# A change to a kernel

A Trainium2 kernel in Tile for eight cores. Each change is traced through the code before it is run; then its result is given, and at the end why.

## The inputs

From the reference program:

~~~python
D_MODEL = 1024
BATCH = 1
SEQ = 2048
DEPTH = 2
GRID_W = 64
CTX_LEN = 256
N_MIXERS = 2
N_A = (DEPTH + 1) // 2
N_B = DEPTH // 2
N_HEADS = 8
NOPE_DIM = 128
ROPE_DIM = 64
V_DIM = 128
Q_LORA = 384
KV_LORA = 256
ATTN_W = N_HEADS * V_DIM
MLA_IN = Q_LORA + KV_LORA + ROPE_DIM + ATTN_W
ROPE_BASE = 10000.0
Q_BLOCK = 128
CONV_W = D_MODEL
CONV_K = 31
CONV_PAD = CONV_K // 2
EPS = 1e-6
kernel_name = "hybrid_mla_conformer_prefix_dit"
_drawn_inputs = setup_float32
def setup_float32(seed: int = 0) -> dict:
    key = jax.random.key(0)
    ks = iter(jax.random.split(key, 32))
    f32 = jnp.float32
    def nrm(shape, scale):
        return jax.random.normal(next(ks), shape, f32) * scale
    d = D_MODEL
    return {
        "x": nrm((BATCH, SEQ, d), 1.0),
        "c": nrm((BATCH, d), 1.0),
        "ctx": nrm((BATCH, CTX_LEN, d), 1.0),
        "c_ctx": nrm((d,), 1.0),
        "w_mod": nrm((DEPTH, d, 3 * d), 0.3 * d ** -0.5),
        "b_mod": nrm((DEPTH, 3 * d), 0.01),
        "g_pre": 1.0 + nrm((DEPTH, d), 0.02),
        "g_post": 1.0 + nrm((DEPTH, d), 0.02),
        "mla_w_in": nrm((N_A, d, MLA_IN), d ** -0.5),
        "mla_g_q": 1.0 + nrm((N_A, Q_LORA), 0.02),
        "mla_w_uq": nrm((N_A, Q_LORA, N_HEADS * (NOPE_DIM + ROPE_DIM)), Q_LORA ** -0.5),
        "mla_g_kv": 1.0 + nrm((N_A, KV_LORA), 0.02),
        "mla_w_ukv": nrm((N_A, KV_LORA, N_HEADS * (NOPE_DIM + V_DIM)), KV_LORA ** -0.5),
        "mla_w_o": nrm((N_A, ATTN_W, d), ATTN_W ** -0.5),
        "cv_w_in": nrm((N_B, d, 3 * CONV_W), d ** -0.5),
        "cv_w_dw": nrm((N_B, CONV_K, 1, CONV_W), CONV_K ** -0.5),
        "cv_b_dw": nrm((N_B, CONV_W), 0.01),
        "cv_g_ln": 1.0 + nrm((N_B, CONV_W), 0.02),
        "cv_b_ln": nrm((N_B, CONV_W), 0.01),
        "cv_w_o": nrm((N_B, CONV_W, d), CONV_W ** -0.5),
    }
def setup_float32(seed=0):
    import zlib
    import numpy as np
    out = dict(_drawn_inputs(seed))
    spreads = {}
    factors = {'ctx': 5.01,
     'c_ctx': 3.106,
     'b_mod': 3.262,
     'g_pre': 8.0,
     'g_post': 8.0,
     'mla_g_q': 8.0,
     'mla_g_kv': 8.0,
     'cv_b_dw': 46.778,
     'cv_g_ln': 35.909,
     'cv_b_ln': 64.0}
    for name, (base, spread) in spreads.items():
        noise = np.random.default_rng([zlib.crc32(name.encode()), seed]).standard_normal(out[name].shape)
        drawn = base * np.exp(spread * noise) if base else spread * noise
        out[name] = __import__('jax').numpy.asarray(drawn.astype(out[name].dtype))
    for name, factor in factors.items():
        out[name] = (out[name] * factor).astype(out[name].dtype)
    return out
def setup_inputs():
    return {k: jnp.asarray(v).astype(jnp.bfloat16) for k, v in setup_float32(0).items()}
~~~

## The kernel

This version passes the check below. Parts that the changes do not touch are left out, as marked.

~~~python
import math
import numpy as np
import concourse.bass as bass
from concourse import mybir
from concourse.libnrt import PhysicalAddress
from concourse.replica_groups import get_dma_mask_from_physical, logical_to_physical_core_id
ACT = mybir.ActivationFunctionType
ALU = mybir.AluOpType
AX = mybir.AxisListType
BF = mybir.dt.bfloat16
F16 = mybir.dt.float16
F32 = mybir.dt.float32
CORES = ("core_a", "core_b", "hbm")
GROUPS = [list(range(8))]
EPS = 1e-6
NT = 320
def input_shard_spec():
    return {
        "ctx": (None, CORES, None),
        "w_mod": (None, None, CORES),
        "b_mod": (None, CORES),
        "mla_w_uq": (None, None, CORES),
        "mla_w_ukv": (None, None, CORES),
    }
def phys_of(logical, node):
    return PhysicalAddress.from_phys(logical_to_physical_core_id(logical, node), node_id=node)
def _rope_tables():
    half = 32
    freqs = (1.0 / (10000.0 ** (np.arange(0, half, 2, dtype=np.float32) / half))).astype(np.float32)
    t = np.arange(2048)
    rows = (t // 64).astype(np.float32)
    cols = (t % 64).astype(np.float32)
    ar = rows[None, :] * freqs[:, None]
    ac = cols[None, :] * freqs[:, None]
    cos = np.concatenate([np.cos(ar), np.cos(ar), np.cos(ac), np.cos(ac)], 0)
    sin = np.concatenate([-np.sin(ar), np.sin(ar), -np.sin(ac), np.sin(ac)], 0)
    return np.concatenate([cos, sin], 0).astype(np.float16)
def kernel(tc, ins, outs):
# ... lines 39 to 56 left out
    u_dram = nc.dram_tensor("u_scratch", [1024, 288], F16, kind="Internal")
    wd_dram = nc.dram_tensor("wd_scratch", [1024, 32], BF, kind="Internal")
    pool_cm = tc.sbuf_pool(name="sb", bufs=1)
    psum_cm = tc.psum_pool(name="ps", bufs=1)
    with pool_cm as sb, psum_cm as ps:
        cur = [0]
        def alloc(shape, dt, name, at=None):
            n = mybir.dt.size(dt)
            for s in shape[1:]:
                n *= s
            n = (n + 31) // 32 * 32
            if at is None:
                off = cur[0]
                cur[0] += n
            else:
                off = at[0]
                at[0] += n
            return sb.tile(shape, dt, name=name, offset=off)
        banks = [ps.tile([128, 512], F32, name=f"bank{i}") for i in range(8)]
        ident = alloc([128, 128], F16, "ident")
        identb = alloc([128, 128], BF, "identb")
        ones = alloc([128, 128], BF, "ones")
        emat = alloc([128, 128], F16, "emat")
        i32m = alloc([128, 32], F16, "i32m")
        maskt = alloc([128, 32], F16, "maskt")
        eps = alloc([128, 1], F32, "eps")
        vecs = alloc([128, 56], F32, "vecs")
        mall0 = alloc([128, 8, 6], F32, "mall0")
# ... lines 85 to 88 left out
        gp1 = alloc([1, 1024], BF, "gp1")
        gg1bc = alloc([128, 1024], F16, "gg1bc")
        xT = alloc([128, 8, NT], BF, "xT")
        sg = alloc([128, 8, 288], F16, "sg")
        wo = alloc([128, 8, 1024], BF, "wo")
        cwo = alloc([128, 8, 1024], BF, "cwo")
        r_x = [cur[0] - 16384]
        xin2 = alloc([128, 3, 1024], BF, "xin2", r_x)
        wc = alloc([128, 256, 32], F16, "wc")
        osend = alloc([128, 8, 288], F16, "osend")
        ot = alloc([128, 8, 288], F16, "ot")
        small = alloc([128, 64], F32, "small")
        sxx = alloc([128, 288], F32, "sxx")
        r1 = [cur[0]]
        win = alloc([128, 8, 704], BF, "win", r1)
        wm0 = alloc([128, 8, 384], BF, "wm0", r1)
        wm1 = alloc([128, 8, 384], BF, "wm1", r1)
        wkr = alloc([128, 8, 128], BF, "wkr", r1)
        r1b = [cur[0]]
        cwin = alloc([128, 8, 2048], BF, "cwin", r1b)
        r1g = [max(r1[0], r1b[0])]
        r1h = [r1g[0]]
        wing = alloc([128, 8, 1024], BF, "wing", r1g)
        cwing = alloc([128, 8, 1024], BF, "cwing", r1h)
        r1_end = r1g[0]
        r2_start = r1_end
        r2 = [r2_start]
        kvall = alloc([128, 3, 8, 288], F16, "kvall", r2)
        cqall = alloc([128, 3, 8, 256], F16, "cqall", r2)
# ... lines 118 to 141 left out
        on = [alloc([128, 128], F16, f"on{i}", r2b) for i in range(2)]
        mx = [alloc([128, 8], F32, f"mx{i}", r2b) for i in range(4)]
        r2a = [max(r2f[0], r2b[0])]
        uq = alloc([128, 3, 256], BF, "uq", r2a)
        ukv = alloc([128, 2, 256], BF, "ukv", r2a)
# ... lines 147 to 150 left out
        tq = alloc([128, 2048], F16, "tq", r2a)
        r2c = [r2_start]
        og = alloc([128, 8, 288], F16, "og", r2c)
        yg = alloc([128, 8, 288], F16, "yg", r2c)
        ysq = alloc([128, 4, 288], BF, "ysq", r2c)
        yg2 = alloc([128, 4, 288], BF, "yg2", r2c)
        xy = alloc([128, 4, 288], BF, "xy", r2c)
        x1 = alloc([128, 8, 288], F16, "x1", r2c)
        h1 = alloc([128, 8, 288], F16, "h1", r2c)
        rsy = alloc([128, 288], F16, "rsy", r2c)
        rs1 = alloc([128, 288], F16, "rs1", r2c)
        lny = alloc([128, 288], F32, "lny", r2c)
        s1t = alloc([128, 288], F32, "s1t", r2c)
        x1tok = alloc([128, 2, 1024], F16, "x1tok", r2c)
        usb = alloc([128, 8, 288], F16, "usb", r2c)
        usig = alloc([128, 2, 288], F16, "usig", r2c)
        ush = alloc([128, 3, 4, 264], F16, "ush", r2c)
        gs = alloc([128, 8, 256], F16, "gs", r2c)
        cT = alloc([128, 8, 256], F16, "cT", r2c)
        csq = alloc([128, 8, 256], BF, "csq", r2c)
        mu = alloc([128, 256], F32, "mu", r2c)
        mu16 = alloc([128, 256], F16, "mu16", r2c)
        var = alloc([128, 256], F32, "var", r2c)
        rl = alloc([128, 256], F16, "rl", r2c)
        z = alloc([128, 8, 256], F16, "z", r2c)
        dg = alloc([128, 8, 128], BF, "dg", r2c)
        yf = alloc([128, 2, 1024], F16, "yf", r2c)
        outsb = alloc([128, 2, 1024], BF, "outsb", r2c)
        r2d = [r1[0] * 0 + cur[0]]
        every = [alloc([128, 8, 1024], BF, f"every{t}", r2d) for t in range(2)]
        E_ = mybir.EngineType
        order_cm = tc.manual_schedule(engines={E_.PE, E_.DVE, E_.Activation, E_.SP, E_.Pool})
        with order_cm:
            pid = nc.sync.partition_id()
            xd = ins["x"][0]
            nc.scalar.preload_act_table_set("silu_and_others")
            nc.sync.dma_start(out=xin[:, 0, :], in_=xd[bass.ds(pid * 256, 128), :])
            nc.sync.dma_start(out=xin[:, 1, :], in_=xd[bass.ds(pid * 256 + 128, 128), :])
            nc.scalar.dma_start(out=cvec[:, 0, :], in_=ins["c"][0].rearrange("(p k) -> p k", p=128))
            nc.scalar.dma_start(out=cvec[:, 1, :], in_=ins["c_ctx"].rearrange("(p k) -> p k", p=128))
            nc.scalar.dma_start(out=xin[32:64, 2, :], in_=ins["ctx"][0])
            nc.sync.dma_start(out=xin[0:16, 2, :], in_=xd[bass.ds((pid * 256 + 2032) % 2048, 16), :])
            nc.sync.dma_start(out=xin[16:32, 2, :], in_=xd[bass.ds((pid * 256 + 256) % 2048, 16), :])
            nc.sync.dma_start(out=wm0[:], in_=ins["w_mod"][0].rearrange("(p k) n -> p k n", p=128))
            nc.scalar.dma_start(out=ident[:], in_=eye_d[:, :])
            nc.gpsimd.dma_start(out=vrow[0:8, :], in_=ins["g_pre"][0].rearrange("(k n) -> k n", n=128))
            nc.gpsimd.dma_start(out=bmt[:], in_=ins["b_mod"][:, :].unsqueeze(0))
            for i, ap in enumerate([ins["g_pre"][1], ins["g_post"][0], ins["cv_b_dw"][0], ins["cv_g_ln"][0], ins["cv_b_ln"][0]]):
                nc.gpsimd.dma_start(out=vrow[8 * i + 8:8 * i + 16, :], in_=ap.rearrange("(k n) -> k n", n=128))
            nc.gpsimd.dma_start(out=vrow[48:51, :], in_=ins["mla_g_q"][0].rearrange("(k n) -> k n", n=128))
            nc.gpsimd.dma_start(out=vrow[51:53, :], in_=ins["mla_g_kv"][0].rearrange("(k n) -> k n", n=128))
            nc.vector.memset(ones[:], 1.0)
            nc.vector.memset(eps[:], EPS)
            nc.vector.memset(small[:, 0:3], 1024.0)
            nc.vector.memset(v[:, :, 128:129], 1.0)
            nc.vector.memset(wdT[:], 0.0)
            nc.vector.memset(osend[:, 0, 0:16], 0.0)
            nc.vector.memset(osend[:, 7, 16:32], 0.0)
            w = ins["mla_w_in"][0].rearrange("(k p) n -> p k n", p=128)
            nc.sync.dma_start(out=win[:, 0:4, :], in_=w[:, 0:4, 0:704])
            nc.sync.dma_start(out=tk[:], in_=tk_d[bass.ds(pid, 1), :, :].rearrange("o p n -> p (o n)"))
            nc.sync.dma_start(out=emat[:], in_=e_d[:, :])
            nc.scalar.activation(csil[:].rearrange("p k s -> p s k"), cvec[:], ACT.Silu)
            nc.scalar.preload_act_table_set("natural_log_exp_and_others")
            mps = banks[7]
            def modulation(l, wm, ns):
                for i in range(3):
                    o = mps[:, i * 2:i * 2 + ns]
                    for k in range(8):
                        nc.tensor.matmul(o, lhsT=wm[:, k, 128 * i:128 * i + 128], rhs=csil[:, k, 0:ns], start=k == 0, stop=False)
                    nc.tensor.matmul(o, lhsT=bmt[0:1, l, 128 * i:128 * i + 128], rhs=ones[0:1, 0:ns], start=False, stop=True)
            def gather(dst, src, pattern):
                with tc.collective(replica_groups=GROUPS, shared_outs=[dst], sems=1) as cc:
                    (recv,) = cc.sems
                    inc = cc.remote_dma_broadcast_einops(dst, src, remote_sem=recv, repeat=pattern)
                    cc.wait_inc(recv, inc, acquire=[dst])
            def rstd(out, src, tmp, n):
                nc.scalar.activation(tmp, src, ACT.Ln, bias=eps[0:tmp.shape[0], :], scale=1.0 / n)
                nc.scalar.activation(out, tmp, ACT.Exp, scale=-0.5)
            nc.scalar.activation(xn[:, 0, :].bitcast(BF), xin[:, 0, :], ACT.Square, accum_out=small[:, 0:1])
            nc.vector.tensor_copy(identb[:], ident[:])
            nc.vector.tensor_tensor_reduce(xn[:, 1, :].bitcast(BF), xin[:, 1, :], xin[:, 1, :], 1.0, 0.0, ALU.mult, ALU.add, small[:, 1:2])
            nc.scalar.activation(xn[0:64, 2, :].bitcast(BF), xin[0:64, 2, :], ACT.Square, accum_out=small[0:64, 2:3])
            rstd(small[:, 8:11], small[:, 0:3], small[:, 4:7], 1024)
            modulation(0, wm0, 2)
            nc.vector.tensor_copy(msend0[:], mps[:, 0:6])
            for t in range(3):
                np_ = 128 if t < 2 else 64
                nc.vector.tensor_scalar(xn[0:np_, t, :], xin[0:np_, t, :], small[0:np_, 8 + t:9 + t], None, op0=ALU.mult)
            gather(mall0[:], msend0[:], "R p f -> S p R f")
            nc.gpsimd.memset(win[0:1, 4, 0:1], 0.0)
# ... lines 242 to 269 left out
            def rotate(eng, wt, s0, d0):
                src = wt[:, :, s0:s0 + 64].rearrange("p k (a b i) -> p k a b i", a=2, b=2)
                dst = wt[:, :, d0:d0 + 64].rearrange("p k (a b i) -> p k a b i", a=2, b=2)
                return src, dst
# ... lines 274 to 306 left out
            def gate_mm(m):
                gp = banks[4 + m % 4][:, 0:288]
                for k in range(8):
                    nc.tensor.matmul(gp, lhsT=wing[:, k, 128 * m:128 * m + 128], rhs=h[:, k, 0:288], start=k == 0, stop=k == 7)
                return gp
            def gate_act(m):
                nc.scalar.activation(sg[:, m, :], banks[4 + m % 4][:, 0:288], ACT.Silu)
# ... lines 314 to 338 left out
            SC = 1.0 / math.sqrt(192.0)
# ... lines 340 to 355 left out
            def queries(i, bks):
                c0 = 512 * i
                for c in range(3):
                    nc.tensor.matmul(bks[0][:], lhsT=uq[:, c, 0:128], rhs=cq_f[:, c, c0:c0 + 512], start=c == 0, stop=c == 2)
                nc.scalar.activation(qn[:, c0:c0 + 512], bks[0][:], ACT.Copy, scale=SC)
                for c in range(3):
                    nc.tensor.matmul(bks[1][:], lhsT=uq[:, c, 128:256], rhs=cq_f[:, c, c0:c0 + 512], start=c == 0, stop=c == 2)
                nc.vector.tensor_tensor(qr[:, c0:c0 + 512], bks[1][:], tq[:, c0:c0 + 512], op=ALU.mult)
# ... lines 364 to 370 left out
            def chunk(i, j, use):
                c0, n = kchunks[j]
                bk = banks[ring[0] % 7]
                ring[0] += 1
                use.append(bk)
                qs = slice(128 * i, 128 * i + 128)
                nc.tensor.matmul(bk[:, 0:n], lhsT=qn[:, qs], rhs=kn[:, c0:c0 + n], start=True, stop=False)
                nc.tensor.matmul(bk[:, 0:n], lhsT=qr[:, qs], rhs=kr[:, c0:c0 + n], start=False, stop=True)
                nc.vector.reduce_max(mx[i % 4][:, j:j + 1], bk[:, 0:n], axis=AX.X)
            def values(i, c_lo, c_hi):
                pt = ptr[i % 3]
                for c in range(c_lo, c_hi):
                    nc.tensor.matmul(obank[:, 0:129], lhsT=pt[:, c, :], rhs=v[:, c, :], start=c == 0, stop=c == 17)
                if c_hi == 18:
                    m = mx[i % 4]
                    m = mx[i % 4]
                    nc.vector.reciprocal(m[:, 6:7], obank[:, 128:129])
                    nc.vector.tensor_scalar(on[i % 2][:], obank[:, 0:128], m[:, 6:7], None, op0=ALU.mult)
            def turn(t, otp=otp):
                nc.tensor.transpose(otp, on[t % 2][:], ident[:])
                r, o = t // 2, 32 + 128 * (t % 2)
                nc.vector.tensor_copy(osend[:, r, o:o + 128], otp)
                if t % 2 == 1 and r < 7:
                    nc.gpsimd.tensor_copy(osend[:, r + 1, 0:16], osend[:, r, 272:288])
                if t % 2 == 0 and r > 0:
                    nc.gpsimd.tensor_copy(osend[:, r - 1, 16:32], osend[:, r, 32:48])
# ... lines 397 to 412 left out
            def softmax(i, use):
                p = pt_[i % 2]
                for (c0, n), bk in zip(kchunks, use):
                    nc.scalar.activation(p[:, c0:c0 + n], bk[:, 0:n], ACT.Exp, bias=mx[i % 4][:, 5:6])
                if i < 15:
                    nc.sync.dma_start_transpose(out=ptr[i % 3][:], in_=p[:])
                    nc.sync.dma_start(out=cwin[:, i // 2, 1024 * (i % 2):1024 * (i % 2) + 1024], in_=cw[:, i // 2, 1024 * (i % 2):1024 * (i % 2) + 1024])
                    if i % 2 == 1:
                        nc.sync.dma_start(out=wo[:, i // 2, :], in_=wow[:, i // 2, :])
            def ring_pair():
                ring[0] += 2
                return [banks[(ring[0] - 2) % 7], banks[(ring[0] - 1) % 7]]
# ... lines 425 to 450 left out
            nc.sync.dma_start(out=wo[:, 7, :], in_=wow[:, 7, :])
            nc.sync.dma_start(out=xin2[:, 0:2, :], in_=xd[bass.ds(pid * 256, 256), :].rearrange("(t p) n -> p t n", p=128))
            nc.sync.dma_start(out=xin2[0:16, 2, :], in_=xd[bass.ds((pid * 256 + 2032) % 2048, 16), :])
            nc.sync.dma_start(out=xin2[16:32, 2, :], in_=xd[bass.ds((pid * 256 + 256) % 2048, 16), :])
            def flip(j):
                c0, n = kchunks[j]
                bk = banks[ring[0] % 7][:].bitcast(F16)
                ring[0] += 1
                for c in range(n // 128):
                    nc.tensor.transpose(bk[:, 128 * c:128 * c + 128], pt_[1][:, c0 + 128 * c:c0 + 128 * c + 128], ident[:])
                nc.vector.tensor_copy(ptr[15 % 3][:, c0 // 128:(c0 + n) // 128, :], bk[:, 0:n].rearrange("p (c q) -> p c q", q=128))
            def gate_late(m):
                gp = banks[ring[0] % 7][:, 0:288]
                ring[0] += 1
                for k in range(8):
                    nc.tensor.matmul(gp, lhsT=wing[:, k, 128 * m:128 * m + 128], rhs=h[:, k, 0:288], start=k == 0, stop=k == 7)
                nc.scalar.activation(sg[:, m, :], gp, ACT.Silu)
            def values_late(t, bk):
                for c in range(18):
                    nc.tensor.matmul(bk[:, 0:129], lhsT=ptr[t % 3][:, c, :], rhs=v[:, c, :], start=c == 0, stop=c == 17)
                m = mx[t % 4]
                nc.vector.reciprocal(m[:, 6:7], bk[:, 128:129])
                nc.vector.tensor_scalar(on[t % 2][:], bk[:, 0:128], m[:, 6:7], None, op0=ALU.mult)
            gate_late(4)
            values(13, 0, 18)
            flip(0)
            flip(1)
            turn(13)
            gate_late(5)
            flip(2)
            flip(3)
            flip(4)
            late = ring_pair()
            values_late(15, late[0])
            values_late(14, late[1])
            turn(15)
            turn(14, late[0][:].bitcast(F16)[:, 512:640])
            gate_late(6)
            gate_late(7)
            nc.scalar.preload_act_table_set("natural_log_exp_and_others")
            for t in range(3):
                np_ = 128 if t < 2 else 32
                xb = banks[t][:].bitcast(BF)
                for k in range(8):
                    nc.tensor.transpose(xb[:, k * np_:(k + 1) * np_], xin2[0:np_, t, 128 * k:128 * k + 128], identb[0:np_, 0:np_])
                pv = xb[:, 0:8 * np_].rearrange("p (k n) -> p k n", k=8)
                if t < 2:
                    nc.vector.tensor_copy(xT[:, :, 32 + 128 * t:160 + 128 * t], pv)
                else:
                    nc.vector.tensor_copy(xT[:, :, 0:32], pv)
            with tc.collective(replica_groups=GROUPS, shared_outs=[ot[:], mall1[:]], sems=2) as cc:
                ra, rb = cc.sems
                ia = cc.remote_dma_broadcast_einops(ot[:], osend[:], remote_sem=ra, rearrange="R p S f -> S p R f")
                ib = cc.remote_dma_broadcast_einops(mall1[:], msend1[:], remote_sem=rb, repeat="R p f -> S p R f")
                cc.wait_inc(ra, ia, acquire=[ot[:]])
                cc.wait_inc(rb, ib, acquire=[mall1[:]])
            nc.gpsimd.memset(cwing[0:1, 0, 0:1], 0.0)
            nc.gpsimd.memset(cwo[0:1, 0, 0:1], 0.0)
            nc.sync.dma_start(out=cwing[:], in_=cw[:, :, 2048:3072])
            nc.sync.dma_start(out=cwo[:], in_=ins["cv_w_o"][0].rearrange("(k p) n -> p k n", p=128))
            for k in range(8):
                nc.vector.tensor_tensor(og[:, k, :], ot[:, k, :], sg[:, k, :], op=ALU.mult)
            sy, sxy, syy = (banks[i][:, 0:288] for i in (5, 6, 7))
            sq8 = pt_[0][:].bitcast(BF).rearrange("p (k n) -> p k n", k=8)
            def y_mm(ms, k):
                for m in ms:
                    nc.tensor.matmul(banks[m % 4][:, 0:288], lhsT=wo[:, k, 128 * m:128 * m + 128], rhs=og[:, k, :], start=k == 0, stop=k == 7)
            def y_out(m):
                yp = banks[m % 4][:, 0:288]
                nc.scalar.activation(ysq[:, m % 4, :], yp, ACT.Square)
                nc.vector.tensor_scalar(yg[:, m, :], yp, gg0[:, m:m + 1], None, op0=ALU.mult)
                nc.scalar.activation(yg2[:, m % 4, :], yg[:, m, :], ACT.Square)
                nc.vector.tensor_tensor(xy[:, m % 4, :], yg[:, m, :], xT[:, m, 0:288], op=ALU.mult)
            def y_sum(m):
                for o, t in ((sy, ysq), (sxy, xy), (syy, yg2)):
                    nc.tensor.matmul(o, lhsT=ones[:], rhs=t[:, m % 4, :], start=m == 0, stop=m == 7)
# ... lines 527 to 554 left out
            def yr_step(k):
                nc.vector.tensor_tensor(yg[:, k:k + 2, :], yg[:, k:k + 2, :], rsy[:].unsqueeze(1).to_broadcast([128, 2, 288]), op=ALU.mult)
            def x1_step(k):
                nc.vector.tensor_tensor(x1[:, k:k + 2, :], yg[:, k:k + 2, :], xT[:, k:k + 2, 0:288], op=ALU.add)
            def og_step(k):
                nc.vector.tensor_tensor(og[:, k, :], x1[:, k, :], rs1[:], op=ALU.mult)
            nc.vector.tensor_tensor(s1t[:], syy, rsy[:], op=ALU.mult)
            yr_step(0)
            nc.vector.scalar_tensor_tensor(s1t[:], sxy, 2.0, s1t[:], op0=ALU.mult, op1=ALU.add)
            nc.vector.tensor_tensor(s1t[:], s1t[:], rsy[:], op=ALU.mult)
            nc.vector.tensor_tensor(s1t[:], s1t[:], sxx[:], op=ALU.add)
            nc.vector.tensor_scalar(s1t[:], s1t[:], 0.0, None, op0=ALU.max)
            x1_step(0)
            yr_step(2)
# ... lines 569 to 571 left out
            x1_step(4)
            rstd(rs1[:], s1t[:], lny[:], 1024)
            nc.scalar.preload_act_table_set("silu_and_others")
            og_step(0)
            og_step(1)
            x1_step(6)
            for k in range(8):
                if k < 3:
                    nc.vector.tensor_scalar(h1[:, k, :], og[:, k, :], a1[:, k:k + 1], m1c[:, k:k + 1], op0=ALU.mult, op1=ALU.add)
                else:
                    nc.scalar.activation(h1[:, k, :], og[:, k, :], ACT.Identity, bias=m1c[:, k:k + 1], scale=a1[:, k:k + 1])
                if k < 6:
                    og_step(k + 2)
            def ba_mm(m, k):
                nc.tensor.matmul(banks[2 * (m % 2)][:, 0:288], lhsT=cwin[:, k, 1024 + 128 * m:1152 + 128 * m], rhs=h1[:, k, :], start=k == 0, stop=k == 7)
                nc.tensor.matmul(banks[2 * (m % 2) + 1][:, 0:288], lhsT=cwin[:, k, 128 * m:128 * m + 128], rhs=h1[:, k, :], start=k == 0, stop=k == 7)
            def ba_out(m):
                b1 = banks[2 * (m % 2)][:, 0:288]
                b0 = banks[2 * (m % 2) + 1][:, 0:288]
                th = usig[:, m % 2, :]
                nc.scalar.activation(th, b1, ACT.Tanh, scale=0.5)
                nc.vector.scalar_tensor_tensor(usb[:, m, 16:272], th[:, 32:288], 1.0, b0[:, 32:288], op0=ALU.add, op1=ALU.mult)
                nc.vector.scalar_tensor_tensor(usb[:, m, 0:16], th[:, 0:16], 1.0, b0[:, 0:16], op0=ALU.add, op1=ALU.mult)
                nc.vector.scalar_tensor_tensor(usb[:, m, 272:288], th[:, 16:32], 1.0, b0[:, 16:32], op0=ALU.add, op1=ALU.mult)
                ends = usb[:, m, :].rearrange("p (a b) -> p a b", b=16)[:, 0:18:17, :]
                nc.vector.tensor_tensor(ends, ends, maskt[:].rearrange("p (a b) -> p a b", b=16), op=ALU.mult)
                dr = u_dram[128 * m:128 * m + 128, :]
                nc.sync.dma_start(out=dr, in_=usb[:, m, :])
                for s in range(4):
                    nc.sync.dma_start(out=ush[32 * s:32 * s + 32, m % 3, :, 0:263], in_=dr.rearrange("(g c) n -> c g n", c=32)[:, :, 8 * s + 1:8 * s + 264])
            def conv(m):
                cp = banks[4][:, 0:256]
                for j in range(8):
                    for g in range(4):
                        nc.tensor.matmul(cp[32 * g:32 * g + 32, :], lhsT=wc[:, (m * 4 + g) * 8 + j, :], rhs=ush[:, m % 3, g, j:j + 256], start=j == 0, stop=j == 7, tile_position=(0, 32 * g))
                nc.scalar.activation(cT[:, m, :], cp, ACT.Identity, bias=B_DW[:, m:m + 1])
                nc.scalar.activation(csq[:, m, :], cp, ACT.Square, bias=B_DW[:, m:m + 1])
            def ln_sum(m):
                nc.tensor.matmul(banks[6][:, 0:256], lhsT=ones[:], rhs=cT[:, m, :], start=m == 0, stop=m == 7)
                nc.tensor.matmul(banks[7][:, 0:256], lhsT=ones[:], rhs=csq[:, m, :], start=m == 0, stop=m == 7)
            def g_mm(m):
                b2 = banks[m % 4][:, 0:256]
                for k in range(8):
                    nc.tensor.matmul(b2, lhsT=cwing[:, k, 128 * m:128 * m + 128], rhs=h1[:, k, 32:288], start=k == 0, stop=k == 7)
            def g_out(m):
                nc.scalar.activation(gs[:, m, :], banks[m % 4][:, 0:256], ACT.Silu)
            for k in range(8):
                ba_mm(0, k)
                ba_mm(1, k)
            ba_out(0)
            ba_out(1)
            for k in range(8):
                nc.tensor.matmul(banks[6 + k // 4][:, 128 * (k % 4):128 * (k % 4) + 128], lhsT=ones[:], rhs=dg[:, k, :], start=True, stop=True)
            for i in range(2):
                nc.tensor.matmul(banks[4 + i][:], lhsT=ones[0:1, :], rhs=gp1[0:1, 512 * i:512 * i + 512], start=True, stop=True)
                nc.scalar.copy(gg1bc[:, 512 * i:512 * i + 512], banks[6 + i][:])
            for i in range(2):
                nc.vector.tensor_tensor(gg1bc[:, 512 * i:512 * i + 512], banks[4 + i][:], gg1bc[:, 512 * i:512 * i + 512], op=ALU.mult)
            for t in range(2):
                tp = banks[5][:].bitcast(F16)
                for k in range(8):
                    nc.tensor.transpose(tp[:, 128 * k:128 * k + 128], x1[:, k, 32 + 128 * t:160 + 128 * t], ident[:])
                nc.vector.tensor_copy(x1tok[:, t, :], tp)
            for m in range(2, 8):
                for k in range(8):
                    ba_mm(m, k)
                ba_out(m)
                conv(m - 2)
                if m >= 3:
                    ln_sum(m - 3)
            g_mm(0)
            g_mm(1)
            g_out(0)
            g_out(1)
            ln_sum(5)
            conv(6)
            g_mm(2)
            g_mm(3)
            g_out(2)
            g_out(3)
            ln_sum(6)
            nc.scalar.preload_act_table_set("natural_log_exp_and_others")
            conv(7)
            g_mm(4)
            ln_sum(7)
            for m in range(5, 8):
                g_mm(m)
            nc.vector.tensor_scalar(mu[:], banks[6][:, 0:256], 1.0 / 1024, None, op0=ALU.mult)
            nc.vector.tensor_tensor(var[:], mu[:], mu[:], op=ALU.mult)
            nc.vector.scalar_tensor_tensor(var[:], banks[7][:, 0:256], 1.0 / 1024, var[:], op0=ALU.mult, op1=ALU.subtract)
            nc.vector.tensor_scalar(var[:], var[:], 0.0, None, op0=ALU.max)
            nc.scalar.activation(var[:], var[:], ACT.Ln, bias=eps[:])
            nc.scalar.activation(rl[:], var[:], ACT.Exp, scale=-0.5)
            nc.vector.tensor_copy(mu16[:], mu[:])
            for m in range(8):
                nc.vector.tensor_tensor(cT[:, m, :], cT[:, m, :], mu16[:], op=ALU.subtract)
            for m in range(4, 8):
                g_out(m)
            for m in range(8):
                nc.vector.tensor_tensor(cT[:, m, :], cT[:, m, :], rl[:], op=ALU.mult)
                nc.scalar.activation(z[:, m, :], cT[:, m, :], ACT.Silu, bias=B_LN[:, m:m + 1], scale=G_LN[:, m:m + 1])
                if m >= 1:
                    nc.vector.tensor_tensor(z[:, m - 1, :], z[:, m - 1, :], gs[:, m - 1, :], op=ALU.mult)
            nc.vector.tensor_tensor(z[:, 7, :], z[:, 7, :], gs[:, 7, :], op=ALU.mult)
            nc.scalar.preload_act_table_set("natural_log_exp_and_others")
            for t in range(2):
                for k in range(8):
                    for i in range(2):
                        nc.tensor.matmul(banks[4 + 2 * t + i][:], lhsT=z[:, k, 128 * t:128 * t + 128], rhs=cwo[:, k, 512 * i:512 * i + 512], start=k == 0, stop=k == 7)
            P2P = mybir.EngineType.Pool
            with tc.collective(replica_groups=GROUPS, shared_outs=[every[0][:], every[1][:]], sems=2) as cc:
                for t in range(2):
                    st = small[:, 16 + 8 * t:24 + 8 * t]
                    for i in range(2):
                        nc.scalar.activation(yf[:, t, 512 * i:512 * i + 512].bitcast(BF), banks[4 + 2 * t + i][:], ACT.Square, accum_out=st[:, i:i + 1])
                    nc.vector.tensor_tensor(st[:, 2:3], st[:, 0:1], st[:, 1:2], op=ALU.add)
                    rstd(st[:, 3:4], st[:, 2:3], st[:, 4:5], 1024)
                    for i in range(2):
                        sl = slice(512 * i, 512 * i + 512)
                        nc.vector.scalar_tensor_tensor(yf[:, t, sl], banks[4 + 2 * t + i][:], st[:, 3:4], gg1bc[:, sl], op0=ALU.mult, op1=ALU.mult)
                        nc.vector.tensor_tensor(outsb[:, t, sl], yf[:, t, sl], x1tok[:, t, sl], op=ALU.add)
                    for arm in tc.SwitchCoreId([P2P], n=128):
                        rank = arm.logical % 8
                        root = phys_of(arm.logical - rank, arm.node_id_4)
                        cc.remote_dma(
                            every[t][:, rank, :],
                            outsb[:, t, :],
                            remote_sem=cc.sems[t],
                            pid=root.pnc,
                            routing_id=root.rid,
                            dma_engine_mask=get_dma_mask_from_physical(arm.pa.phys, root.phys),
                        )
                        if rank == 0:
                            total = 0
                            for r in range(8):
                                total += bin(get_dma_mask_from_physical(phys_of(arm.logical + r, arm.node_id_4).phys, root.phys)).count("1")
                            cc.wait_inc(cc.sems[t], total, acquire=[every[t][:]])
                    with tc.If(pid == 0):
                        nc.sync.dma_start(out=outs[0][0].rearrange("(r t p) f -> p r t f", p=128, t=2)[:, :, t, :], in_=every[t][:])
~~~

## The check

Each version is built for the chip and then run in the instruction-level simulator with its race detector on. The run must end, and the outputs must be finite and agree with the reference within bounds. A version can fail by a data race, a semaphore race, a deadlock, NaN or inf, wrong values, a read of memory that it has not written, or a refusal by the build. The simulator fills memory that was never written with NaN and refuses most reads of bytes that still belong to an earlier tile. Tile gives a tile its slot at its first write; tiles of one tag take their slots in the order in which the code first writes them, while other ready work may be reordered; a deadlock over slots is found when the kernel is built.

## Change 1, to the kernel above

~~~diff
--- before.py
+++ after.py
@@ -99,6 +99,7 @@
         ot = alloc([128, 8, 288], F16, "ot")
         small = alloc([128, 64], F32, "small")
         sxx = alloc([128, 288], F32, "sxx")
+        mhalf = alloc([128, 1], F32, "mhalf")
         r1 = [cur[0]]
         win = alloc([128, 8, 704], BF, "win", r1)
         wm0 = alloc([128, 8, 384], BF, "wm0", r1)
@@ -164,20 +165,21 @@
         x1tok = alloc([128, 2, 1024], F16, "x1tok", r2c)
         usb = alloc([128, 8, 288], F16, "usb", r2c)
         usig = alloc([128, 2, 288], F16, "usig", r2c)
-        ush = alloc([128, 3, 4, 264], F16, "ush", r2c)
-        gs = alloc([128, 8, 256], F16, "gs", r2c)
-        cT = alloc([128, 8, 256], F16, "cT", r2c)
-        csq = alloc([128, 8, 256], BF, "csq", r2c)
-        mu = alloc([128, 256], F32, "mu", r2c)
-        mu16 = alloc([128, 256], F16, "mu16", r2c)
-        var = alloc([128, 256], F32, "var", r2c)
-        rl = alloc([128, 256], F16, "rl", r2c)
-        z = alloc([128, 8, 256], F16, "z", r2c)
+        ush = alloc([128, 8, 4, 264], F16, "ush", r2c)
+        gs = [alloc([128, 8, 128], F16, f"gs{b}", r2c) for b in range(2)]
+        cT = [alloc([128, 8, 128], F16, f"cT{b}", r2c) for b in range(2)]
+        csq = [alloc([128, 8, 128], BF, f"csq{b}", r2c) for b in range(2)]
+        mu16 = [alloc([128, 128], F16, f"mu{b}", r2c) for b in range(2)]
+        rl = [alloc([128, 128], F16, f"rl{b}", r2c) for b in range(2)]
+        lst = [alloc([128, 8], F32, f"lst{b}", r2c) for b in range(2)]
+        dgl = [alloc([128, 2, 128], F16, f"dgl{b}", r2c) for b in range(2)]
+        z = [alloc([128, 8, 128], F16, f"z{b}", r2c) for b in range(2)]
         dg = alloc([128, 8, 128], BF, "dg", r2c)
-        yf = alloc([128, 2, 1024], F16, "yf", r2c)
-        outsb = alloc([128, 2, 1024], BF, "outsb", r2c)
-        r2d = [r1[0] * 0 + cur[0]]
-        every = [alloc([128, 8, 1024], BF, f"every{t}", r2d) for t in range(2)]
+        yf = alloc([128, 2, 1024], F32, "yf", [r2_start])
+        pieces = [(0, 0, 512), (0, 512, 512)] + [(1, 256 * i, 256) for i in range(4)]
+        outsb = [alloc([128, n], BF, f"outsb{q}", r2c) for q, (t, c0, n) in enumerate(pieces)]
+        r2d = [cur[0]]
+        every = [alloc([128, 8, n], BF, f"every{q}", r2d) for q, (t, c0, n) in enumerate(pieces)]
         E_ = mybir.EngineType
         order_cm = tc.manual_schedule(engines={E_.PE, E_.DVE, E_.Activation, E_.SP, E_.Pool})
         with order_cm:
@@ -201,6 +203,7 @@
             nc.gpsimd.dma_start(out=vrow[51:53, :], in_=ins["mla_g_kv"][0].rearrange("(k n) -> k n", n=128))
             nc.vector.memset(ones[:], 1.0)
             nc.vector.memset(eps[:], EPS)
+            nc.gpsimd.memset(mhalf[:], -0.5)
             nc.vector.memset(small[:, 0:3], 1024.0)
             nc.vector.memset(v[:, :, 128:129], 1.0)
             nc.vector.memset(wdT[:], 0.0)
@@ -476,7 +479,6 @@
             flip(0)
             flip(1)
             turn(13)
-            gate_late(5)
             flip(2)
             flip(3)
             flip(4)
@@ -485,6 +487,7 @@
             values_late(14, late[1])
             turn(15)
             turn(14, late[0][:].bitcast(F16)[:, 512:640])
+            gate_late(5)
             gate_late(6)
             gate_late(7)
             nc.scalar.preload_act_table_set("natural_log_exp_and_others")
@@ -596,25 +599,52 @@
                 ends = usb[:, m, :].rearrange("p (a b) -> p a b", b=16)[:, 0:18:17, :]
                 nc.vector.tensor_tensor(ends, ends, maskt[:].rearrange("p (a b) -> p a b", b=16), op=ALU.mult)
                 dr = u_dram[128 * m:128 * m + 128, :]
-                nc.sync.dma_start(out=dr, in_=usb[:, m, :])
+                nc.gpsimd.dma_start(out=dr, in_=usb[:, m, :])
                 for s in range(4):
-                    nc.sync.dma_start(out=ush[32 * s:32 * s + 32, m % 3, :, 0:263], in_=dr.rearrange("(g c) n -> c g n", c=32)[:, :, 8 * s + 1:8 * s + 264])
-            def conv(m):
-                cp = banks[4][:, 0:256]
+                    nc.sync.dma_start(out=ush[32 * s:32 * s + 32, m, :, 0:263], in_=dr.rearrange("(g c) n -> c g n", c=32)[:, :, 8 * s + 1:8 * s + 264])
+            cring = [0]
+            def conv(m, b):
+                cp = banks[4 + cring[0] % 2][:, 0:128]
+                cring[0] += 1
                 for j in range(8):
                     for g in range(4):
-                        nc.tensor.matmul(cp[32 * g:32 * g + 32, :], lhsT=wc[:, (m * 4 + g) * 8 + j, :], rhs=ush[:, m % 3, g, j:j + 256], start=j == 0, stop=j == 7, tile_position=(0, 32 * g))
-                nc.scalar.activation(cT[:, m, :], cp, ACT.Identity, bias=B_DW[:, m:m + 1])
-                nc.scalar.activation(csq[:, m, :], cp, ACT.Square, bias=B_DW[:, m:m + 1])
-            def ln_sum(m):
-                nc.tensor.matmul(banks[6][:, 0:256], lhsT=ones[:], rhs=cT[:, m, :], start=m == 0, stop=m == 7)
-                nc.tensor.matmul(banks[7][:, 0:256], lhsT=ones[:], rhs=csq[:, m, :], start=m == 0, stop=m == 7)
-            def g_mm(m):
-                b2 = banks[m % 4][:, 0:256]
-                for k in range(8):
-                    nc.tensor.matmul(b2, lhsT=cwing[:, k, 128 * m:128 * m + 128], rhs=h1[:, k, 32:288], start=k == 0, stop=k == 7)
-            def g_out(m):
-                nc.scalar.activation(gs[:, m, :], banks[m % 4][:, 0:256], ACT.Silu)
+                        nc.tensor.matmul(cp[32 * g:32 * g + 32, :], lhsT=wc[:, (m * 4 + g) * 8 + j, :], rhs=ush[:, m, g, j + 128 * b:j + 128 * b + 128], start=j == 0, stop=j == 7, tile_position=(0, 32 * g))
+                nc.scalar.activation(cT[b][:, m, :], cp, ACT.Identity, bias=B_DW[:, m:m + 1])
+            def conv_sq(m, b):
+                nc.vector.tensor_tensor(csq[b][:, m, :], cT[b][:, m, :], cT[b][:, m, :], op=ALU.mult)
+            def ln_sum(m, b):
+                nc.tensor.matmul(banks[6 + b][:, 0:1], lhsT=cT[b][:, m, :], rhs=ones[:, 0:1], start=m == 0, stop=False)
+                nc.tensor.matmul(banks[6 + b][:, 1:2], lhsT=csq[b][:, m, :], rhs=ones[:, 0:1], start=False, stop=m == 7)
+            def g_mm(ms, b, bank):
+                for m in ms:
+                    for k in range(8):
+                        nc.tensor.matmul(bank[:, 128 * (m % 4):128 * (m % 4) + 128], lhsT=cwing[:, k, 128 * m:128 * m + 128], rhs=h1[:, k, 32 + 128 * b:160 + 128 * b], start=k == 0, stop=k == 7)
+            def g_out(q, b, bank):
+                nc.scalar.activation(gs[b][:, 4 * q:4 * q + 4, :], bank[:].rearrange("p (m n) -> p m n", m=4), ACT.Silu)
+            def ln_stats(b):
+                st = lst[b]
+                nc.vector.tensor_scalar(st[:, 0:2], banks[6 + b][:, 0:2], 1.0 / 1024, None, op0=ALU.mult)
+                nc.vector.tensor_scalar(dgl[b][:, 0, :], ident[:], st[:, 0:1], None, op0=ALU.mult)
+                nc.vector.scalar_tensor_tensor(st[:, 2:3], st[:, 0:1], st[:, 0:1], st[:, 1:2], op0=ALU.mult, op1=ALU.subtract)
+                nc.vector.tensor_scalar(st[:, 3:4], st[:, 2:3], -1.0, 0.0, op0=ALU.mult, op1=ALU.max)
+                nc.vector.tensor_scalar(st[:, 5:6], st[:, 3:4], EPS, None, op0=ALU.add)
+                nc.gpsimd.tensor_tensor(st[:, 4:5], st[:, 5:6], mhalf[:], op=ALU.pow)
+            def ln_spread(b, i):
+                if i == 1:
+                    nc.vector.tensor_scalar(dgl[b][:, 1, :], ident[:], lst[b][:, 4:5], None, op0=ALU.mult)
+                o = banks[6 + b][:, 128 + 128 * i:256 + 128 * i]
+                nc.tensor.matmul(o, lhsT=ones[:], rhs=dgl[b][:, i, :], start=True, stop=True)
+                nc.scalar.copy((mu16, rl)[i][b][:], o)
+            def ln_center(b):
+                for q in range(2):
+                    nc.vector.tensor_tensor(cT[b][:, 4 * q:4 * q + 4, :], cT[b][:, 4 * q:4 * q + 4, :], mu16[b][:].unsqueeze(1).to_broadcast([128, 4, 128]), op=ALU.subtract)
+            def ln_scale(m, b):
+                nc.vector.tensor_tensor(cT[b][:, m, :], cT[b][:, m, :], rl[b][:], op=ALU.mult)
+                nc.scalar.activation(z[b][:, m, :], cT[b][:, m, :], ACT.Silu, bias=B_LN[:, m:m + 1], scale=G_LN[:, m:m + 1])
+            def z_gate(m, b):
+                nc.vector.tensor_tensor(z[b][:, m, :], z[b][:, m, :], gs[b][:, m, :], op=ALU.mult)
+            def out_mm(b, k, i):
+                nc.tensor.matmul(banks[2 * b + i][:], lhsT=z[b][:, k, :], rhs=cwo[:, k, 512 * i:512 * i + 512], start=k == 0, stop=k == 7)
             for k in range(8):
                 ba_mm(0, k)
                 ba_mm(1, k)
@@ -627,8 +657,8 @@
                 nc.scalar.copy(gg1bc[:, 512 * i:512 * i + 512], banks[6 + i][:])
             for i in range(2):
                 nc.vector.tensor_tensor(gg1bc[:, 512 * i:512 * i + 512], banks[4 + i][:], gg1bc[:, 512 * i:512 * i + 512], op=ALU.mult)
-            for t in range(2):
-                tp = banks[5][:].bitcast(F16)
+            def rows(t):
+                tp = banks[7][:].bitcast(F16)
                 for k in range(8):
                     nc.tensor.transpose(tp[:, 128 * k:128 * k + 128], x1[:, k, 32 + 128 * t:160 + 128 * t], ident[:])
                 nc.vector.tensor_copy(x1tok[:, t, :], tp)
@@ -636,75 +666,125 @@
                 for k in range(8):
                     ba_mm(m, k)
                 ba_out(m)
-                conv(m - 2)
+                if m < 4:
+                    rows(m - 2)
                 if m >= 3:
-                    ln_sum(m - 3)
-            g_mm(0)
-            g_mm(1)
-            g_out(0)
-            g_out(1)
-            ln_sum(5)
-            conv(6)
-            g_mm(2)
-            g_mm(3)
-            g_out(2)
-            g_out(3)
-            ln_sum(6)
-            nc.scalar.preload_act_table_set("natural_log_exp_and_others")
-            conv(7)
-            g_mm(4)
-            ln_sum(7)
-            for m in range(5, 8):
-                g_mm(m)
-            nc.vector.tensor_scalar(mu[:], banks[6][:, 0:256], 1.0 / 1024, None, op0=ALU.mult)
-            nc.vector.tensor_tensor(var[:], mu[:], mu[:], op=ALU.mult)
-            nc.vector.scalar_tensor_tensor(var[:], banks[7][:, 0:256], 1.0 / 1024, var[:], op0=ALU.mult, op1=ALU.subtract)
-            nc.vector.tensor_scalar(var[:], var[:], 0.0, None, op0=ALU.max)
-            nc.scalar.activation(var[:], var[:], ACT.Ln, bias=eps[:])
-            nc.scalar.activation(rl[:], var[:], ACT.Exp, scale=-0.5)
-            nc.vector.tensor_copy(mu16[:], mu[:])
-            for m in range(8):
-                nc.vector.tensor_tensor(cT[:, m, :], cT[:, m, :], mu16[:], op=ALU.subtract)
-            for m in range(4, 8):
-                g_out(m)
-            for m in range(8):
-                nc.vector.tensor_tensor(cT[:, m, :], cT[:, m, :], rl[:], op=ALU.mult)
-                nc.scalar.activation(z[:, m, :], cT[:, m, :], ACT.Silu, bias=B_LN[:, m:m + 1], scale=G_LN[:, m:m + 1])
-                if m >= 1:
-                    nc.vector.tensor_tensor(z[:, m - 1, :], z[:, m - 1, :], gs[:, m - 1, :], op=ALU.mult)
-            nc.vector.tensor_tensor(z[:, 7, :], z[:, 7, :], gs[:, 7, :], op=ALU.mult)
-            nc.scalar.preload_act_table_set("natural_log_exp_and_others")
-            for t in range(2):
-                for k in range(8):
+                    conv(m - 3, 0)
+                if m >= 4:
+                    conv_sq(m - 4, 0)
+            g_mm(range(0, 4), 0, banks[0])
+            g_out(0, 0, banks[0])
+            conv(5, 0)
+            conv_sq(4, 0)
+            g_mm(range(4, 8), 0, banks[1])
+            g_out(1, 0, banks[1])
+            conv(6, 0)
+            conv_sq(5, 0)
+            for m in range(5):
+                ln_sum(m, 0)
+            conv(7, 0)
+            conv_sq(6, 0)
+            conv_sq(7, 0)
+            ln_sum(5, 0)
+            conv(0, 1)
+            ln_sum(6, 0)
+            ln_sum(7, 0)
+            ln_stats(0)
+            conv(1, 1)
+            ln_spread(0, 0)
+            ln_center(0)
+            conv(2, 1)
+            ln_spread(0, 1)
+            ln_scale(0, 0)
+            ln_scale(1, 0)
+            z_gate(0, 0)
+            conv(3, 1)
+            for m in range(2, 8):
+                ln_scale(m, 0)
+                z_gate(m - 1, 0)
+            z_gate(7, 0)
+            P2P = mybir.EngineType.Pool
+            outr = outs[0][0].rearrange("(r t p) f -> p r t f", p=128, t=2)
+            with tc.collective(replica_groups=GROUPS, shared_outs=[e[:] for e in every], sems=len(pieces)) as cc:
+                def finish(b):
+                    st = small[:, 16 + 8 * b:24 + 8 * b]
                     for i in range(2):
-                        nc.tensor.matmul(banks[4 + 2 * t + i][:], lhsT=z[:, k, 128 * t:128 * t + 128], rhs=cwo[:, k, 512 * i:512 * i + 512], start=k == 0, stop=k == 7)
-            P2P = mybir.EngineType.Pool
-            with tc.collective(replica_groups=GROUPS, shared_outs=[every[0][:], every[1][:]], sems=2) as cc:
-                for t in range(2):
-                    st = small[:, 16 + 8 * t:24 + 8 * t]
-                    for i in range(2):
-                        nc.scalar.activation(yf[:, t, 512 * i:512 * i + 512].bitcast(BF), banks[4 + 2 * t + i][:], ACT.Square, accum_out=st[:, i:i + 1])
-                    nc.vector.tensor_tensor(st[:, 2:3], st[:, 0:1], st[:, 1:2], op=ALU.add)
-                    rstd(st[:, 3:4], st[:, 2:3], st[:, 4:5], 1024)
+                        junk = outsb[b][:] if b == 0 and i == 0 else ysq[:].rearrange("p a n -> p (a n)")[:, 0:512]
+                        nc.scalar.activation(junk, banks[2 * b + i][:], ACT.Square, scale=1.0 / 32, accum_out=st[:, i:i + 1])
                     for i in range(2):
                         sl = slice(512 * i, 512 * i + 512)
-                        nc.vector.scalar_tensor_tensor(yf[:, t, sl], banks[4 + 2 * t + i][:], st[:, 3:4], gg1bc[:, sl], op0=ALU.mult, op1=ALU.mult)
-                        nc.vector.tensor_tensor(outsb[:, t, sl], yf[:, t, sl], x1tok[:, t, sl], op=ALU.add)
-                    for arm in tc.SwitchCoreId([P2P], n=128):
-                        rank = arm.logical % 8
-                        root = phys_of(arm.logical - rank, arm.node_id_4)
-                        cc.remote_dma(
-                            every[t][:, rank, :],
-                            outsb[:, t, :],
-                            remote_sem=cc.sems[t],
-                            pid=root.pnc,
-                            routing_id=root.rid,
-                            dma_engine_mask=get_dma_mask_from_physical(arm.pa.phys, root.phys),
-                        )
-                        if rank == 0:
-                            total = 0
-                            for r in range(8):
-                                total += bin(get_dma_mask_from_physical(phys_of(arm.logical + r, arm.node_id_4).phys, root.phys)).count("1")
-                            cc.wait_inc(cc.sems[t], total, acquire=[every[t][:]])
-                    with tc.If(pid == 0):
-                        nc.sync.dma_start(out=outs[0][0].rearrange("(r t p) f -> p r t f", p=128, t=2)[:, :, t, :], in_=every[t][:])
+                        nc.vector.tensor_tensor(yf[:, b, sl], banks[2 * b + i][:], gg1bc[:, sl], op=ALU.mult)
+                    nc.vector.scalar_tensor_tensor(st[:, 2:3], st[:, 0:1], st[:, 1:2], eps[:], op0=ALU.add, op1=ALU.add)
+                    nc.gpsimd.tensor_tensor(st[:, 3:4], st[:, 2:3], mhalf[:], op=ALU.pow)
+                    for q, (t, c0, n) in enumerate(pieces):
+                        if t == b:
+                            nc.vector.scalar_tensor_tensor(outsb[q][:], yf[:, t, c0:c0 + n], st[:, 3:4], x1tok[:, t, c0:c0 + n], op0=ALU.mult, op1=ALU.add)
+                def send(b):
+                    for q, (t, c0, n) in enumerate(pieces):
+                        if t == b:
+                            for arm in tc.SwitchCoreId([P2P], n=128):
+                                rank = arm.logical % 8
+                                root = phys_of(arm.logical - rank, arm.node_id_4)
+                                cc.remote_dma(
+                                    every[q][:, rank, :],
+                                    outsb[q][:],
+                                    remote_sem=cc.sems[q],
+                                    pid=root.pnc,
+                                    routing_id=root.rid,
+                                    dma_engine_mask=get_dma_mask_from_physical(arm.pa.phys, root.phys),
+                                )
+                def receive(b):
+                    for q, (t, c0, n) in enumerate(pieces):
+                        if t == b:
+                            for arm in tc.SwitchCoreId([P2P], n=128):
+                                rank = arm.logical % 8
+                                root = phys_of(arm.logical - rank, arm.node_id_4)
+                                if rank == 0:
+                                    total = 0
+                                    for r in range(8):
+                                        total += bin(get_dma_mask_from_physical(phys_of(arm.logical + r, arm.node_id_4).phys, root.phys)).count("1")
+                                    cc.wait_inc(cc.sems[q], total, acquire=[every[q][:]])
+                            with tc.If(pid == 0):
+                                nc.sync.dma_start(out=outr[:, :, t, c0:c0 + n], in_=every[q][:])
+                for k in range(8):
+                    for i in range(2):
+                        out_mm(0, k, i)
+                conv(4, 1)
+                for m in range(4):
+                    conv_sq(m, 1)
+                finish(0)
+                send(0)
+                for m in range(3):
+                    ln_sum(m, 1)
+                conv(5, 1)
+                conv(6, 1)
+                for m in range(3, 5):
+                    ln_sum(m, 1)
+                conv(7, 1)
+                for m in range(4, 8):
+                    conv_sq(m, 1)
+                g_mm(range(0, 2), 1, banks[0])
+                for m in range(5, 8):
+                    ln_sum(m, 1)
+                ln_stats(1)
+                g_mm(range(2, 4), 1, banks[0])
+                ln_spread(1, 0)
+                ln_center(1)
+                g_out(0, 1, banks[0])
+                g_mm(range(4, 8), 1, banks[1])
+                ln_spread(1, 1)
+                ln_scale(0, 1)
+                ln_scale(1, 1)
+                z_gate(0, 1)
+                g_out(1, 1, banks[1])
+                for m in range(2, 8):
+                    ln_scale(m, 1)
+                    z_gate(m - 1, 1)
+                z_gate(7, 1)
+                receive(0)
+                for k in range(8):
+                    for i in range(2):
+                        out_mm(1, k, i)
+                finish(1)
+                send(1)
+                receive(1)
~~~

### Trace

1. Hunks in order.
 - `mhalf` [128,1] F32 is new.
 - `ush` grows to eight slots. `gs`, `cT`, `csq`, `mu16`, `rl` and `z` split into pairs by token half `b`; `lst` and `dgl` are new; `mu` and `var` go. `yf` becomes F32 at `r2_start`; `outsb` and `every` become six pieces.
 - `mhalf` gets a Pool memset.
 - `gate_late(5)` moves after `turn(14, ...)`.
 - `ba_out` stores through Pool's queue and loads `ush` slot `m`. The convolution, layer-norm and gate helpers are rewritten on banks 0, 1, 4, 5, 6 and 7.
 - The row transposes become `rows(t)` on bank 7.
 - The tail is reordered by half, with six semaphores and `finish`, `send` and `receive`.

2. Space. The r2c list changes by `ush` +10560, `lst` +64, `dgl` +1024, `yf` -4096, `mu` -1024 and `var` -1024, or +5504 bytes. `mhalf` adds 32 to the base. The printed part of the base is 75232 bytes; with 49152 for r1 and 80192 for r2c it reaches 204576. The Trainium skill's page on SBUF gives about 208 KiB usable, or 212992. Lines 85 to 88 and most of the earlier r2 lists are left out, so the exact total cannot be formed. No overflow is shown.

3. Does `yf` at `r2_start` hit live data? It covers 2*1024*4 = 8192 bytes; `og` and `yg` occupy 9216 from there. `og` is last read by the `h1` loop and `yg` by `x1_step(6)`, both far before `finish(0)`. `ysq`, which takes the Square junk, starts at +9216, clear of `yf`; 512 of its 1152 columns are written and never read as values. The junk written to `outsb[0]` is [128,512], its exact shape, and is overwritten by the real result later in program order. These overlays hold.

4. `every` occupies 16*1024*2 = 32768 bytes at `cur[0]`, exactly `cwin`'s span. `cwin` is last read by `ba_mm(7, 7)`, before the collective opens. `cwing` and `cwo` lie outside. The pieces' columns are 512+512 and 4*256, together 1024 for each half.

5. `gate_late(5)` takes one ring bank later than before. `late = ring_pair()` therefore receives two different banks, but both are taken from the same `ring` counter, and the late values write them with `start=c == 0`. `turn(14, ...)` puts its transpose in columns 512:640 of the F16 view, bytes 1024 to 1279, while `values_late(15, ...)` used bytes 0 to 515 of that bank. By then `on[1]` has been computed from it. Then `gate_late(5)` takes the next ring slot. No overlap is visible.

6. `ush` bounds: for `b = 1`, `j = 7`, the read is columns 135 to 262, within the loaded 0:263. Slot `m` runs 0 to 7 of eight. The first read, `conv(0, 0)`, comes at m = 3, after `ba_out(0)` loaded slot 0; `conv(4, 0)` comes at m = 7; `conv(7, 0)` follows `ba_out(7)`. Every slot is loaded before use.

7. Two sums share bank 6+b. Is one destroyed by the other's start? Only the m = 0 matmul on column 0 has `start=True`; column 1 starts with `start=False`. By the Trainium skill's page on PSUM, the first clears the bits of the whole bank on the quadrants written, so column 1's first matmul overwrites and later ones add. `ln_spread` uses columns 128:384 of the same bank with `start=True`, but only after `ln_stats(b)` has read columns 0:2. `rows(0)` and `rows(1)` use bank 7 at m = 2 and 3, before the half-1 sums begin. This is sound.

8. Layer-norm arithmetic: `st[:,2]` = mean*mean - E2, negated and clamped to at least 0, then EPS added and raised to -0.5 by Pool on SBUF operands. `mhalf` is written at the head. Pool touches no PSUM here. `finish` scales by 1/32 before Square, so the accumulators sum to the mean square; adding `eps` and taking the power gives the old rstd. The values agree.

9. Half 0 producers against consumers. `conv_sq(m - 4, 0)` for m = 4..7 writes `csq[0]` slots 0..3; then come `conv_sq(4, 0)` and `conv_sq(5, 0)`. The loop `for m in range(5): ln_sum(m, 0)` reads slots 0..4, all written. `conv_sq(6, 0)` and `conv_sq(7, 0)` precede `ln_sum(5, 0)`, `ln_sum(6, 0)` and `ln_sum(7, 0)`. Each `cT[0]` slot is written by its `conv` first. Half 0 closes.

10. Half 1, the same count. `conv(0..3, 1)` are issued before the collective and `conv(4, 1)` inside it. Then `for m in range(4): conv_sq(m, 1)` writes `csq[1]` slots 0, 1, 2, 3. `for m in range(3): ln_sum(m, 1)` reads slots 0, 1, 2. After `conv(5, 1)` and `conv(6, 1)` comes `for m in range(3, 5): ln_sum(m, 1)`, which reads slots 3 and 4. Who wrote slot 4? The only writer of `csq[b]` is `conv_sq`, and `conv_sq(4, 1)` belongs to `for m in range(4, 8): conv_sq(m, 1)`, which stands after `conv(7, 1)`, later in the program. So the matmul with `lhsT=csq[b][:, m, :]` at m = 4, b = 1 reads 256 bytes per partition that nothing has written under that name.

11. Could a dependency or the schedule mend it? Tile derives dependencies from program order: the read at m = 4 precedes the write, so the later `conv_sq(4, 1)` is made to wait for the read, not the reverse. The schedule is manual for PE and DVE, which fixes only each engine's own order; between the two engines that dependency makes the order stand. `cT[1]` slot 4 was written by `conv(4, 1)`; only the square is missing. The bytes are part of the r2 region used by earlier attention tiles, so they hold an older tile's data or the NaN fill. Either is a forbidden read, on every schedule.

12. Remaining places. `ln_sum(5..7, 1)` follow `conv_sq(4..7, 1)`. `g_mm` on bank 0 at half 1 follows `finish(0)`'s reads of banks 0 and 1 in program order, and `out_mm(1, ...)` uses banks 2 and 3. Each of the six semaphores has its own piece and its own wait. The removed table preloads belonged to the removed Ln/Exp calls; no Ln or Exp remains after the Silu set is loaded.

13. Weighing: the one certain fault is the fifth half-1 sum reading `csq[1]` slot 4 before its square is made. It does not depend on timing. No deadlock or race is shown to be met earlier. The forecast is a failure by a read of unwritten or foreign bytes; NaN or wrong variance would be the consequence only if the read were let through.

Verdict before the run: it reads memory that it has not written, or goes out of bounds (chance of passing: 4 in 100).

### Result

The version read memory that it had not written, or went out of bounds.

~~~text
concourse.bass_interp.WorkerFailure: Worker process crashed during simulation: 1 (exit code 1), 2 (exit code 1), 3 (exit code 1), 4 (exit code 1), 5 (exit code 1), 6 (exit code 1), 7 (exit code 1), 8 (exit code 1)
Worker 1 raised RuntimeError: Attempt to read data for sbuf tensor csq1_201 (id: 96) accessed memory that's potentially conflicting with
- qr_177 (line 74, id: 72)
(The other workers' errors are in this exception's `raised`, and on stderr.)
~~~

## Trying a fix

Steps 10 and 11 found this fault: the message's `csq1_201` is `csq[1]`, read by `ln_sum(4, 1)` before `conv_sq(4, 1)`, and `qr_177` is the older tile left there. The square must come first; `conv(4, 1)` already precedes the first squaring loop, so that loop can take it.

~~~diff
--- before.py
+++ after.py
@@ -751,5 +751,5 @@
                         out_mm(0, k, i)
                 conv(4, 1)
-                for m in range(4):
+                for m in range(5):
                     conv_sq(m, 1)
                 finish(0)
@@ -762,5 +762,5 @@
                     ln_sum(m, 1)
                 conv(7, 1)
-                for m in range(4, 8):
+                for m in range(5, 8):
                     conv_sq(m, 1)
                 g_mm(range(0, 2), 1, banks[0])
~~~

The first loop now squares slots 0 to 4 after `conv(4, 1)`, and the second squares 5 to 7 after `conv(7, 1)`, so each slot is written once, before its sum. No space or bank changes. The remaining risk is a fault hidden behind the first in `finish`, `send` or `receive`, which the failing run may never have reached; their buffers and six semaphores appear consistent. Chance of passing: 88 in 100.

The patched version passed the check.

The run confirms that the squares must precede their sums, and that nothing hidden behind the refused read fails this check; the patched version was not run on a chip. The patch cures the fault. In the Vector queue, `finish(0)`'s instructions now stand behind a square that needs `conv(4, 1)`'s output. The square could also stand straight after `conv(5, 1)`, before the sums that read it.

## Why change 1 failed

The rule is that a read of bytes still owned by an earlier tile is in most cases refused, and that a later write cannot serve it; the first half comes from the check's statement. Before the change, `conv(m)` wrote `cT` and `csq` together, and `ln_sum(m)` always came after it, so no sum could run ahead of its square.

A chip would be harmed (not run): the code adds old bytes, read as bfloat16, into the sum of squares, so the variance of half 1 would be wrong.

The trace in hindsight. The forecast before the first run was right, and by the real cause. Step 10 decided it, by counting `conv_sq` writes against `ln_sum` reads for half 1; step 11 rightly saw that a later write cannot serve an earlier read. Step 5's "`gate_late(5)` takes one ring bank later than before" is false: it takes its bank five ring places later, because three `flip` calls and `ring_pair()` now take theirs first, each one place earlier than before. Step 2's space question also rested on left-out lines; the results settle that the build accepted the space. The patched version's pass bears out that this was the one fault the check finds.

To carry over. When a value's writer and its readers are split into separately ordered calls, list for each buffer which slots have been written, in program order, before each read; here that is the squares before the sums, once for each half.
